# A change to a kernel

A Trainium2 kernel in raw Bass. Each change is traced through the code before it is run; then its result is given, and at the end why.

## The inputs

From the reference program:

~~~python
D_MODEL = 1024
BATCH = 1
SEQ = 512
DEPTH = 2
HEAD_DIM = 64
FOX_HEADS = 8
NSA_HEADS = 8
NSA_KV_HEADS = 2
NSA_GROUP = NSA_HEADS // NSA_KV_HEADS
CMP_BLOCK = 32
CMP_STRIDE = 16
CMP_HIDDEN = 4 * HEAD_DIM
SEL_BLOCK = 64
SEL_TOPK = 16
WINDOW = 512
Q_BLOCK = 128
ROPE_THETA = 500000.0
ROPE_DIM = HEAD_DIM // 4
D_FF = 4 * D_MODEL
RMS_EPS = 1e-6
FORGET_BIAS_INIT = 3.0
FORCE_SCORE = 1e6
NEG_BIG = -1e30
FOX_W = FOX_HEADS * HEAD_DIM
NSA_W = NSA_HEADS * HEAD_DIM
KV_W = NSA_KV_HEADS * HEAD_DIM
SPLITS = (FOX_W, FOX_W, FOX_W, FOX_HEADS, NSA_W, 6 * KV_W, 3 * NSA_HEADS, D_MODEL, D_MODEL)
D_IN = sum(SPLITS)
GRID_W = 64
ROPE_THETA_2 = 10000.0
EPS = 1e-6
PLE_DIM = 256
MLA_HEADS = 8
MLA_Q_LORA = 256
MLA_KV_LORA = 128
MLA_NOPE = 64
MLA_ROPE = 32
MLA_V = 64
GLA_HEADS = 4
GLA_DK = 64
GLA_DV = 128
GLA_GATE_RANK = 16
GLA_GATE_NORM = 16.0
GLA_CHUNK = 64
GQA_HEADS = 16
GQA_KV_HEADS = 4
GQA_HEAD_DIM = 64
N_EXPERTS = 16
EC_CAPACITY_FACTOR = 2
EXPERT_FF = 1024
def setup_inputs(seed=0):
    out = dict(first_inputs(seed))
    for name, value in second_inputs(seed + 1).items():
        if name != "x":
            out[name + "_2"] = value
    return out
def setup_inputs(seed=0):
    import zlib
    import numpy as np
    out = dict(_drawn_inputs(seed))
    spreads = {}
    factors = {'norm_mix': 5.205,
     'b_forget': 3.276,
     'cmp_pos': 8.0,
     'cmp_b1': 8.0,
     'cmp_b2': 6.051,
     'norm_mlp': 3.282,
     'mla_q_norm_2': 8.0,
     'mla_kv_norm_2': 8.0,
     'gla_gate_b_fwd_2': 8.0,
     'gla_gate_w_bwd_2': 3.178,
     'gla_gate_b_bwd_2': 8.0,
     'gla_norm_2': 8.0,
     'gqa_q_norm_2': 8.0,
     'gqa_k_norm_2': 8.0,
     'ple_gate_b_2': 8.0}
    for name, (base, spread) in spreads.items():
        noise = np.random.default_rng([zlib.crc32(name.encode()), seed]).standard_normal(out[name].shape)
        drawn = base * np.exp(spread * noise) if base else spread * noise
        out[name] = __import__('jax').numpy.asarray(drawn.astype(out[name].dtype))
    for name, factor in factors.items():
        out[name] = (out[name] * factor).astype(out[name].dtype)
    return out
~~~

## The kernel

This version passes the check below. Parts that the changes do not touch are left out, as marked.

~~~python
from contextlib import ExitStack, contextmanager
import itertools
import numpy as np
import concourse.bass as bass
from concourse import mybir
F32 = mybir.dt.float32
F32R = mybir.dt.float32r
U32 = mybir.dt.uint32
ALU = mybir.AluOpType
ACT = mybir.ActivationFunctionType
AX = mybir.AxisListType
P = 128
T = 512
TT = T // P
D = 1024
DC = D // P
BANK = 512
NB = 8
RING = 4
SLOT = 2048
SPLITS = 2
EPS = 1e-6
NEG = -1e30
HD = 64
DEPTH = 2
LEAD = -1
H1 = 8
LO = 32
COL_QA, COL_KA, COL_VA, COL_F, COL_QB = 0, 512, 1024, 1536, 1544
# ... lines 30 to 34 left out
CMP_HID = 256
ALPHA = (2.0 * DEPTH) ** 0.25
NE = 16
# ... lines 38 to 43 left out
def sbuf(nc, name, shape, dt):
    return nc.sbuf_tensor(f"{name}_{next(SERIAL)}", shape, dt)
# ... lines 46 to 48 left out
    def __init__(self, eng, sem, base=0):
        self.eng, self.sem, self.n = eng, sem, base
# ... lines 51 to 70 left out
def stage(nc, label, names, clear=()):
    bank = SEMS.banks[SEMS.now]
    SEMS["now"] ^= 1
    sems = dict(zip(names.split(), bank, strict=False))
    assert len(sems) == len(names.split())
    with nc.Block() as block:
        @block.sync
        def _(sp):
            for run in runs_of(SEMS.used):
                sp.sem_clear(run)
        yield block, Names(**sems)
    SEMS["used"] = list(sems.values()) + list(clear)
# ... lines 83 to 101 left out
    def prefetch(self, eng, tiles, n=RING):
# ... lines 103 to 107 left out
def out(rows, cols, mm, a=None, v=None, behind=0, run=None, bank=None, first=True, final=True, needs=None):
# ... lines 109 to 111 left out
def flips(C, src, dst, n=DC, halves=False):
    return Names(C=C, src=src, dst=dst, n=n, rms=None, halves=halves)
# ... lines 114 to 117 left out
    return Names(C=C, src=lambda i, j: rows[:, i, j * P:(j + 1) * P], dst=h, n=DC,
                 halves=False, rms=Names(gain=gain))
def beside(names, sp, pe, act, dve, pool, sp_after=()):
    return Names(names=names, sp=sp, pe=pe, act=act, dve=dve, pool=pool, sp_after=dict(sp_after))
IDLE_PASSES = 12
def gemm(nc, label, ps, ring, tiles, pre=0, nxt=(), lead=None, also=(), side=None, banks=NB, kept=None, begun=False, carry=None):
# ... lines 124 to 133 left out
        marks = pair(nc, ctx, f"{label}_m", [P, n_w - len(whole)]) if len(whole) < n_w else None
# ... lines 135 to 143 left out
        last = [sum(len(os) for os in outs_of[:n + 1]) for n in range(len(tiles))]
        landed, per_slot = [], [0] * RING
# ... lines 146 to 150 left out
        first = tiles[0].kc if n_w and not tiles[0].raw else 1
        assert not (begun and lead)
        parts = 0 if begun else min(4, first)
# ... lines 154 to 160 left out
        bank = [k % banks if o.bank is None else o.bank for k, o in enumerate(outs)]
        before = [max((j for j in range(k) if bank[j] == bank[k] and (outs[j].a or outs[j].v)), default=None) for k in range(len(outs))]
# ... lines 163 to 338 left out
    return out(rows, T, [m for j, k in enumerate(ks) for m in products(w[:, j, c0:c0 + rows], acts[:, k, :])], **evac)
def tm(w, acts, i, c0, cols, ks, **evac):
    return out(P, cols, [m for j, k in enumerate(ks) for m in products(acts[:, k, i * P:(i + 1) * P], w[:, j, c0:c0 + cols])], **evac)
def to(dst, eng, scale=1.0, func=ACT.Copy):
# ... lines 343 to 345 left out
def split_into(nc, label, jobs):
    with stage(nc, label, "hi_done done") as (block, s):
        @block.scalar
        def _(act):
            for src, dst, scale in jobs:
                act.activation(dst.hi, src, ACT.Copy, scale=1.0 if scale is None else scale).then_inc(s.hi_done, 1)
# ... lines 352 to 381 left out
                    dve.tensor_copy(dst, ps[:, n % NB, :]).then_inc(s.evac_v, 1)
# ... lines 383 to 389 stand in the diff
        return {"causal": (i + 1) * P, "full": T}[kind]
    def first_q(kb):
        return kb * P if kind == "causal" else 0
# ... lines 393 to 400 stand in the diff
    def bank_of(g):
        return O_BANK + (chunks_done[g] - closes(g)) % 2
    pieces = [1 if c and (g == 0 or closes(g - 1)) else 0 for g, c in enumerate(gr.cmp for gr in groups)]
    mixed_by = [sum(TT + p for p in pieces[:g + 1]) for g in range(len(groups))]
    BEGIN_PARTS = 4
    def begin_part(step):
        q = [(n + 1) * nu // (BEGIN_PARTS + 1) for n in range(BEGIN_PARTS)].index(step)
        return slice(q * SLOT // BEGIN_PARTS, (q + 1) * SLOT // BEGIN_PARTS), q + 1
    begin_at = [(n + 1) * nu // (BEGIN_PARTS + 1) for n in range(BEGIN_PARTS)] if begin else []
    last_group = len(groups) - 1 if begin else len(groups)
    begin_ready = ring.sets[ring.now][0]
    with ExitStack() as ctx:
        def sb(name, shape):
            return ctx.enter_context(sbuf(nc, f"{label}_{name}", shape, F32))
# ... lines 415 to 420 left out
        top, total, inv = (sb(n, [P, 8, 2]) for n in ("top", "total", "inv"))
# ... lines 422 to 428 left out
        with stage(nc, label, names) as (block, s):
            def landing(g, i):
# ... lines 431 to 441 stand in the diff
            @block.tensor
            def _(pe):
                def scores(u):
                    g, i = units[u]
                    n = keys(i)
                    if u >= 2:
                        pe.wait_ge(s.exped, 2 * (u - 1))
                    banks = [ps[:, S_BANK + 2 * (u % 2) + a, :] for a in range(2)]
                    more = []
# ... lines 451 to 461 stand in the diff
                    if cmp and u == 0:
                        pe.wait_ge(s.sel_made, 1)
                    for j, (a, lhsT, rhs, lo, hi) in enumerate(more):
                        mm = pe.matmul(banks[a][:, lo:hi], lhsT, rhs, start=False, stop=(j >= len(more) - 2))
                    mm.then_inc(s.scored, 1)
                def flip(u):
# ... lines 468 to 473 left out
                    for a in range(2):
                        for kb in range(n // P):
                            mm = pe.transpose(flat[:, a * n + kb * P:a * n + (kb + 1) * P], probs[:, u % (LAG + 1), a, kb * P:(kb + 1) * P], C.ident[:, :])
                    mm.then_inc(s.flipped, 1)
# ... lines 478 to 484 stand in the diff
                            pe.wait_ge(s.o_done, chunks_done[g] - closes(g) - 1)
                        if pieces[g]:
                            r = groups[g].cmp
                            for a in range(2):
# ... lines 489 to 494 stand in the diff
                    mm.then_inc(s.mixed, 1)
# ... lines 496 to 527 left out
            def _(act):
                def exponentials(u):
                    g, i = units[u]
                    n = keys(i)
                    act.wait_ge(s.maxed, u + 1)
                    if u > LAG:
                        act.wait_ge(s.flipped, u - LAG)
                    if u >= 8:
                        act.wait_ge(s.inverse, u - 7)
# ... lines 537 to 543 stand in the diff
                        return
                    act.wait_ge(s.flipped, u + 1)
                    if g >= sets:
                        act.wait_ge(s.mixed, mixed_by[g - 1] - (TT - 1 - i) if kind == "causal" else mixed_by[g - 2])
                    act.activation(*landing(g, i), ACT.Copy).then_inc(s.copied_a, 1)
                def keep(g):
                    if closes(g) and g < last_group:
                        act.wait_ge(s.mixed, mixed_by[g])
                        act.activation(oT.hi[:, groups[g].chunk, :], ps[:, bank_of(g), :], ACT.Copy).then_inc(s.o_hi, 1)
                for step in range(nu + LAG + 2 + TT):
# ... lines 554 to 561 left out
                    if step in begin_at:
                        cols, q = begin_part(step)
                        act.wait_ge(begin_ready, 16)
                        act.activation(begin.hi[:, cols], ring.slots[:, 0, cols], ACT.Copy).then_inc(s.begun_hi, 1)
# ... lines 566 to 571 left out
            def _(pool):
                for u in range(nu):
                    if cmp and u == C_SCORES + 2:
# ... lines 575 to 577 left out
                        pool.tensor_tensor(v, v, c_small[:, 1, :].unsqueeze(2).broadcast_to(shape), ALU.mult).then_inc(s.c_normed, 1)
                    g, i = units[u]
                    n = keys(i)
                    pool.wait_ge(s.inverse, u + 1)
                    for a in range(2):
                        p = probs[:, u % (LAG + 1), a, 0:n]
                        gate = groups[g].gate(a, i) if groups[g].gate else C.ones[:, 0:1]
# ... lines 585 to 587 left out
            def _(dve):
                def peaks(u):
# ... lines 590 to 595 stand in the diff
                        dve.wait_ge(s.peaked, u + 1)
                        peak = dve.tensor_tensor(top[:, u % 8, :], top[:, u % 8, :], groups[g].sharp(i), ALU.mult)
                    peak.then_inc(s.maxed, 1)
                def inverses(u):
                    g, i = units[u]
                    dve.wait_ge(s.exped, 2 * (u + 1))
                    if u >= 8:
                        dve.wait_ge(s.normed, u - 7)
                    dve.reciprocal(inv[:, u % 8, :], total[:, u % 8, :]).then_inc(s.inverse, 1)
                def take(u):
                    g, i = units[u]
                    if by_act[u]:
                        return
# ... lines 609 to 615 stand in the diff
                        dve.wait_ge(s.o_hi, chunks_done[g])
                        dve.tensor_tensor(oT.lo[:, c, :], ps[:, bank_of(g), :], oT.hi[:, c, :].bitcast(F32), ALU.subtract).then_inc(s.o_done, 1)
                v = pc[:, :, :, :, :].rearrange("p a i r n -> p (a i r) n") if cmp else None
                for step in range(nu + LAG + 2 + TT):
                    if cmp and step == 0:
                        dve.tensor_copy(cmp.sel[:, :, :], C.heads.unsqueeze(2).broadcast_to([P, H1, P])).then_inc(s.sel_made, 1)
                    u = step - LAG - 2 - (TT - 1)
                    if u >= 0 and u % TT == TT - 1:
                        keep(u // TT)
                    if step < nu:
# ... lines 626 to 633 stand in the diff
                        dve.wait_ge(s.c_scored, 1)
                        c_ps = ps[:, 6:8, :].rearrange("p a (j n) -> p (a j) n", n=32)
                        dve.tensor_reduce(c_small[:, 0, :], c_ps, AX.X, ALU.max).then_inc(s.c_max, 1)
                        dve.wait_ge(s.c_max, 1)
                        dve.tensor_tensor(v, c_ps, c_small[:, 0, :].unsqueeze(2).broadcast_to([P, 32, 32]), ALU.subtract).then_inc(s.c_less, 1)
# ... lines 639 to 660 left out
    act_chain.link(act.activation(t, t, ACT.Exp, scale=-1.0))
# ... lines 662 to 664 left out
def block1_layer(nc, ps, ring, C, x, I, l, pre, nxt):
    with ExitStack() as ctx:
        def sb(name, shape, c=ctx):
            return c.enter_context(sbuf(nc, name, shape, F32))
# ... lines 669 to 671 left out
        y_tiles, mixed_of, oT_of = mix_tiles(I, l, sga, sgb)
        y_begun = pair(nc, ctx, "y_begun", [P, SLOT])
        with ExitStack() as c2:
            kvc, qa = sb("kvc", [P, 4, T], c2), sb("qa", [P, 4, T], c2)
            kc2, vc2 = kvc[:, 0:2, :], kvc[:, 2:4, :]
            negc = c2.enter_context(sbuf(nc, "negc", [P, T], F32R))
            ka, va = (sb(n, [P, 4, T], c2) for n in ("ka", "va"))
# ... lines 679 to 684 stand in the diff
                            lambda w: [fm(w, h, 128 * j, P, range(DC), **to(dst[:, j0 + j, :], "AV"[j], scale)) for j in range(2)])
            def by_token(cols, outs):
                return tile(DC, 256, lambda slot: [(slot[:, :, a:a + w], W(w_in, DC, b, w)) for a, b, w in cols],
                            lambda w: [tm(w, h, i, 0, 256, range(DC), **to(outs[:, i, :], "AV"[i % 2])) for i in range(TT)])
            def heads(cols, evacs):
# ... lines 690 to 703 left out
            small, small_loads = compress_tables(nc, c2, I, l, (sga[0:1, 6, CMP_HID:2 * CMP_HID], sga[0:1, 7, P:P + CMP_HID]))
            tail = sb("n1_tables", [P, BANK], c2)
            side = prepare_beside(ps, C, I, fg, g, kvc, negc, (qb, ksd, kwd), sga, sgb, tail, small, small_loads)
            tiles = [columns(COL_QB + 256 * n, qb, s8, 2 * n) for n in range(2)]
# ... lines 708 to 715 left out
            tiles += [gates(dst, COL_GA + 1024 * m + 256 * n, 2 * n) for m, dst in enumerate((sga, sgb)) for n in range(4)]
            kcmp, vcmp = side.kcmp, side.vcmp
# ... lines 718 to 724 stand in the diff
                    return slice(64 * a, 64 * a + 64)
                groups = []
# ... lines 727 to 730 left out
                for c in range(4):
                    for b, kk in ((1, ksd), (2, kwd)):
                        groups.append(Names(chunk=4 + c, qk=lambda a, c=c, kk=kk: (qb[rows(a), c, :], kk[rows(a), c // 2, :]),
                                            v=lambda a, kb, c=c, b=b: vsw[:, kb, (b - 1) * 128 + c // 2 * 64:(b - 1) * 128 + c // 2 * 64 + 64],
                                            bias=None, gate=lambda a, i, c=c, b=b: g[:, i, 6 * c + 3 * a + b:6 * c + 3 * a + b + 1],
# ... lines 736 to 742 stand in the diff
            oT_of.append(h)
            w_out = residual_tiles(I["w_out"][l], mixed, DC, added(x), needs=lambda q: 8 * q + 7)
# ... lines 745 to 747 left out
QUARTERS, HOMES, IN_TURN = 4, 3, 11
# ... lines 749 to 755 left out
def feed_forward(nc, ctx, ps, ring, C, x, w_up, w_down, gain, nxt):
    def sb(name, shape):
        return ctx.enter_context(sbuf(nc, name, shape, F32))
# ... lines 759 to 763 left out
    ones, small = sb("mlp_ones", [P, P]), sb("mlp_small", [P, 4, TT])
# ... lines 765 to 785 left out
        at = number(m, n) % HOMES
# ... lines 787 to 792 left out
        at = slice(i * P, i * P + P)
# ... lines 794 to 1160 left out
def mix_tiles(I, l, sga, sgb):
# ... lines 1162 to 1173 left out
    tiles = [tile(4, 512, lambda slot, name=name, c=c: [(slot, W(I[name][l], 4, 512 * c, 512))],
# ... lines 1175 to 1178 left out
def residual_tiles(w, actT, chunks, add, row0=0, needs=None, pairwise=False):
    held, quarters = [], chunks // 4
    def piece(w, c, i, q, **more):
        return out(P, 512, [m for j in range(4) for m in products(actT[:, 4 * q + j, i * P:(i + 1) * P], w[:, j, :])],
                   bank=4 * c + i, first=(q == 0), needs=needs(q) if needs and c == 0 and i == 0 else None, **more)
# ... lines 1184 to 1201 left out
def nothing(eng, s):
    pass
# ... lines 1204 to 1214 stand in the diff
                sp.dma_start(x[:, 0, :], I["x"][0][0:P, :]).then_inc(x_in[0], 16)
                with nc.allow_non_contiguous_dma("small tables"):
# ... lines 1217 to 1222 left out
                sp.wait_ge(s.tables_in, 16 * len(tables))
            @block.scalar
            def _(act):
                act.wait_ge(s.columns_in, 16)
                act.activation(st[:, 2, 0:1], C.eps[:, :], ACT.Sqrt)
                for i in range(TT):
                    act.wait_ge(x_in[i], 16)
                    act.activation(rows[:, i, :], x[:, i, :], ACT.Square, accum_out=st[:, 0, i:i + 1]).then_inc(s.squared, 1)
# ... lines 1231 to 1237 stand in the diff
                for i in range(TT):
                    dve.wait_ge(s.std, i + 1)
                    dve.reciprocal(C.rstd[:, i:i + 1], st[:, 1, i:i + 1]).then_inc(s.rstd, 1)
                    dve.wait_ge(s.rstd, i + 1)
                    dve.tensor_scalar(rows[:, i, :], x[:, i, :], C.rstd[:, i:i + 1], None, ALU.mult).then_inc(s.scaled, 1)
def final_norm_beside(C, x, grow, gain_dram, at):
    def sp(sp, s):
        sp.dma_start(grow[:, :], gain_dram.rearrange("(a n) -> a n", a=1).broadcast_to([P, D])).then_inc(s.n_gain, 16)
    def scale(i):
# ... lines 1247 to 1251 left out
def layer_norm_beside(nc, ctx, C, x, gain_dram, bias_dram, label):
# ... lines 1253 to 1256 left out
    def sp(sp, s):
        for n, dram in enumerate((gain_dram, bias_dram)):
            sp.dma_start(rows[:, n, :], dram.rearrange("(a n) -> a n", a=1).broadcast_to([P, D])).then_inc(s.l_rows, 16)
# ... lines 1260 to 1277 left out
    def row(i, both=True):
# ... lines 1279 to 1282 left out
    def deviation(i):
        def go(act, s):
            act.wait_ge(s.l_moments, i + 1)
            act.activation(st[:, i, 2:3], st[:, i, 1:2], ACT.Sqrt, bias=C.eps[:, :]).then_inc(s.l_std, 1)
# ... lines 1287 to 1290 left out
    def sb(name, shape):
        return ctx.enter_context(sbuf(nc, name, shape, F32))
    cols = sb("ccols", [P, 32])
# ... lines 1294 to 1304 left out
PREP_BANKS = 6
# ... lines 1306 to 1340 left out
        for dst, src in ((cos, I["c_cos1"]), (sin, I["c_sin1"])):
            sp.dma_start(dst, src).then_inc(s.r_tables, 16)
    def load_small(sp, s):
        for dst, src in loads:
# ... lines 1345 to 1449 left out
        first = g[:, 0, 0:24].rearrange("p (h b) -> p h b", b=3)[:, :, 0]
# ... lines 1451 to 1473 left out
    side = beside(names, sp, {8: flip_gates, OUT_CMP: blocks_ready, OUT_GA + 1: flip_hidden, OUT_GA + 2: second_layer, OUT_GA + 4: swap_compressed},
                  {11: forget, 13: open_gates, OUT_CMP_END: gelu_ready, OUT_GA: rotations_done, OUT_GA + 3: keep_keys, OUT_GB + 4: forget_done},
                  {6: rotate(0), 7: rotate(1), 9: make_blocks, 11: rotate(2), 13: rotate(3), 15: sum_logs, OUT_GA + 1: keep_hidden, OUT_GA + 3: keep_values, OUT_GA + 7: rotate_keys},
                  pool, {3: load_small, 6: swap_pair(0), 7: swap_pair(1), 8: swap_pair(2), 9: swap_pair(3)})
    side.update(kcmp=kcmp, vcmp=vcmp, h_tm=h_tm, blk=blk, b1=b1)
    return side
def sums_norm(nc, label, ps, C, jobs, add, back, ring=None, nxt=()):
# ... lines 1481 to 1522 left out
def even_beside(nc, ctx, ps, C, I, x, ring, n_split, cq, ckv, cs, gq, gk, lr, og, small, gains, add, back):
    def sb(name, shape, dt=F32):
        return ctx.enter_context(sbuf(nc, name, shape, dt))
# ... lines 1526 to 1531 left out
    tables = [(gains[:, 0:2], I["mla_q_norm_2"][0].rearrange("(j p) -> p j", p=P)),
              (gains[:, 2:3], I["mla_kv_norm_2"][0].rearrange("(j p) -> p j", p=P)), (add[:, :, :], I["c_add2"]), (back[:, :, :], I["c_back2"])]
# ... lines 1534 to 1537 left out
    landed = 16 * len(tables)
    roots, rs = cum[0:2, 0:2, :], cs[0:2, 0, :]
    back_r = cs.hi[0:2, 1, 0:3 * P].rearrange("p (n m) -> p n m", n=3)
    squares = [first_ex[:, 0, :], first_ex[:, 1, :], spare[:, 3, :]]
# ... lines 1542 to 1551 left out
        for dst, src in tables:
# ... lines 1553 to 1649 left out
    def exponentials(*ns):
        def go(act, s):
            if ns[0] == 0:
                decays(act, s)
            for n in ns:
# ... lines 1655 to 1662 left out
                act.activation(ex[n % 2][:, 1, :], cum[:, at(c, d), :], ACT.Exp, scale=-1.0).then_inc(s.e_exped, 1)
# ... lines 1664 to 1685 left out
    def keep_a(n):
        def go(act, s):
            act.wait_ge(s.e_flipped, n + 1)
            act.activation(cum[:, at(*jobs[n]), :], ps[:, FLIP_BANK + n, :], ACT.Copy).then_inc(s.e_kept, 1)
# ... lines 1690 to 1706 left out
    side = beside(names, sp,
# ... lines 1708 to 1712 left out
                   22: keep_v(1), 24: keep_v(3)},
# ... lines 1714 to 1747 stand in the diff
                    i, d = groups[g]
                    if g:
                        pe.wait_ge(s.masked, g)
# ... lines 1751 to 1754 left out
                    mm.then_inc(s.scored, 1)
                def mix(g):
                    i, d = groups[g]
                    pe.wait_ge(s.masked, g + 1)
# ... lines 1759 to 1761 left out
                    mm.then_inc(s.mixed, 1)
                def states(i):
                    parts = [(n, c, d) for n in (2 * i, 2 * i + 1) for c in range(2) for d in range(2) if (d, n) not in ((0, 0), (1, nch - 1))]
# ... lines 1765 to 1768 left out
                    mm.then_inc(s.out_done, 1)
                for m, (step, d) in enumerate(updates):
                    n, _ = order[d][step]
                    b = (n % 2) * GC
                    if m >= 2:
                        pe.wait_ge(s.updated, m - 1)
# ... lines 1775 to 1777 left out
                    mm.then_inc(s.grown, 1)
                    if m in behind:
# ... lines 1780 to 1785 stand in the diff
                    states(i)
# ... lines 1787 to 1804 stand in the diff
                    dve.copy_predicated(att[:, d, :, :], mask[:, d, :, :].bitcast(U32),
                                        ps[:, S_BANK_G:S_BANK_G + 2, 0:256]).then_inc(s.masked, 1)
                for m, (step, d) in enumerate(updates):
                    n, to = order[d][step]
                    dve.wait_ge(s.grown, m + 1)
                    if step:
                        dve.wait_ge(s.updated, m - 1)
                    for c in range(2):
                        for a in range(2):
                            rows, cols = slice(64 * a, 64 * a + 64), slice(128 * a, 128 * a + 128)
                            last = dve.scalar_tensor_tensor(st[rows, d, c, to, cols], st[rows, d, c, n, cols],
                                                            dec[rows, c, d, n:n + 1], ps[rows, m % 2, 256 * c + 128 * a:256 * c + 128 * a + 128], ALU.mult, ALU.add)
# ... lines 1817 to 1835 stand in the diff
            tile(DC, 192, lambda slot: [(slot[:, :, 0:160], W(w_in, DC, E["ckv"], 160)), (slot[:, :, 160:192], W(w_in, DC, E["lr"], 32))], None)]
# ... lines 1837 to 1862 left out
        qh, _, _, turned = late
# ... lines 1864 to 1866 left out
        _, kh, vm, _ = late
# ... lines 1868 to 1909 left out
def even_mixer(nc, outer, ps, ring, C, I, x, mixT, og, nxt):
    w_in, w_uq, w_ukv = I["w_in_even_2"][0], I["w_uq_2"][0], I["w_ukv_2"][0]
    E = EVEN
    with ExitStack() as ctx:
        def sb(name, shape, c=ctx):
            return c.enter_context(sbuf(nc, name, shape, F32))
        perm, cos, sin = sb("perm2", [P, P], outer), sb("cos2", [P, T], outer), sb("sin2", [P, T], outer)
        kx, cs = sb("kx", [96, T], outer), pair(nc, outer, "c_split", [P, 3, T])
        tables = [(perm[:, :], I["c_perm2"]), (cos[:, :], I["c_cos2"]), (sin[:, :], I["c_sin2"])]
        with ExitStack() as c2:
            small, back = sb("e_small", [P, P], c2), sb("back2", [2, 3, P], c2)
            gains, add, gain = small[:, 0:3], small[:, 8:14].rearrange("p (n m) -> p n m", m=2), small[:, 16:16 + DC]
            cq, ckv = sb("cq", [P, 2, T], c2), sb("ckv", [P, 1, T], c2)
# ... lines 1923 to 1928 stand in the diff
                    return tile(DC, 256, lambda slot: [(slot, W(w_in, DC, c0, 256))],
# ... lines 1930 to 1933 left out
                tiles = [
# ... lines 1935 to 1940 left out
                tiles += [tokens(E[n] + 256 * m, dst[:, :, 256 * m:256 * m + 256]) for n, dst in (("gv", gv), ("gr", gr)) for m in range(2)]
                with nc.allow_non_contiguous_dma("narrow columns"):
                    gemm(nc, "ei", ps, ring, tiles, 2, lead=rms_flips(C, C.gains[2 * DEPTH], h, ring), also=tables,
# ... lines 1944 to 1950 stand in the diff
            turned = sb("turned", [P, 2, T], c2)
            w_cs += [qh, kh, vm, turned]
            gemm(nc, "uq", ps, ring, uq, RING, side=ropes_beside(nc, c2, ps, qh, kh, kx, turned, perm, cos, sin), banks=TURN_BANK)
        groups = [Names(chunk=c, qk=lambda a, c=c: (qh[:, 2 * c + a, :], kh[:, 2 * c + a, :]),
# ... lines 1955 to 1959 left out
def odd_mixer(nc, ps, ring, C, I, x, mixT, nxt, begin):
    w_in = I["w_in_odd_2"][0]
    with ExitStack() as ctx:
        def sb(name, shape, c=ctx):
            return c.enter_context(sbuf(nc, name, shape, F32))
        q, k, v, rq = sb("oq", [P, 8, T]), sb("ok", [P, 4, T]), sb("ov", [P, TT, 256]), sb("orq", [P, TT, 16])
        with ExitStack() as c2:
# ... lines 1967 to 1976 left out
            tiles = [tile(DC, 256, lambda slot: [(slot, W(w_in, DC, 1024, 256))],
# ... lines 1978 to 1987 left out
        groups = [Names(chunk=c, qk=lambda a, c=c: (q[rows(a), c, :], k[rows(a), c // 2, :]),
                        v=lambda a, kb, c=c: v[:, kb, HD * (c // 2):HD * (c // 2) + HD], bias=None, gate=None, cmp=None,
                        sharp=lambda i, c=c: rq[:, i, 2 * c:2 * c + 2]) for c in range(8)]
# ... lines 1991 to 1993 left out
    def sb(name, shape, dt=F32):
        return ctx.enter_context(sbuf(nc, name, shape, dt))
    Q_OUT, V_OUT = 2, 10
    turning = [(q[:, 0:2, :], 0), (q[:, 2:4, :], 1), (k[:, 0:2, :], None), (q[:, 4:6, :], 2), (k[:, 2:4, :], None), (q[:, 6:8, :], 3)]
    before = [sum(x.shape[1] for x, _ in turning[:n]) for n in range(len(turning) + 1)]
    small, back = sb("o_small", [P, BANK]), sb("back3", [8, 4, P])
# ... lines 2000 to 2004 left out
    gn = [I[n][0].rearrange("(d a) -> d a", a=1) for n in ("gqa_q_norm_2", "gqa_k_norm_2")]
    tables = ([(gains[64 * m:64 * m + 64, n:n + 1], gn[n]) for m in range(2) for n in range(2)]
              + [(ones[:, :], I["c_add3"]), (back[:, :, :], I["c_back3"]), (cos[:, :], I["c_cos3"]), (sin[:, :], I["c_sin3"])])
# ... lines 2008 to 2023 left out
        for dst, src in tables:
# ... lines 2025 to 2135 left out
    side = beside(names, sp,
                  {3: sum_keys(0), 4: sum_keys(2), 5: flip_keys, 6: then(spread_keys(0), sum_queries(0)), 7: spread_keys(2), 8: sum_queries(1),
                   9: sum_queries(2), V_OUT + 1: sum_queries(3)},
                  {2: square_keys, 4: root_keys, 5: split_hi, 7: root_queries(0), 9: root_queries(1), V_OUT: root_queries(2), V_OUT + 2: root_queries(3)},
                  {2: tables_in, 4: invert_keys, 5: then(split_lo, rotate(0)), 6: scale_keys(0), 7: then(scale_keys(2), rotate(1)),
                   8: then(invert_queries(0), rotate(2)), 9: then(invert_queries(1), rotate(3)), V_OUT: then(invert_queries(2), rotate(4)),
# ... lines 2142 to 2147 left out
    def sb(name, shape):
        return ctx.enter_context(sbuf(nc, f"{name}{i}", shape, F32))
# ... lines 2150 to 2321 left out
        def sb(name, shape, dt=F32):
            return ctx.enter_context(sbuf(nc, f"{name}{i}", shape, dt))
# ... lines 2324 to 2626 left out
def block2_layer(nc, ps, ring, C, x, I, i, store, nxt):
    late, w_p = {n: [] for n in ("xT", "pb", "acc")}, []
    ple = ple_tiles(I, i, late["xT"], late["pb"], C, late["acc"], w_p)
    with ExitStack() as ctx:
# ... lines 2631 to 2636 left out
        else:
# ... lines 2638 to 2640 left out
            lead = flips(C, lambda i, j: og[:, i, j * P:(j + 1) * P], mixT[:, 4:8, :], 4)
        gemm(nc, f"w_o{i}", ps, ring, w_o, RING, ple, lead, side=layer_norm_beside(nc, ctx, C, x, I["ln1_g_2"][i], I["ln1_b_2"][i], f"ln1{i}"),
             kept=begun, begun=begun is not None, carry=carry)
    with ExitStack() as ctx:
        def sb(name, shape, c=ctx):
            return c.enter_context(sbuf(nc, f"{name}{i}", shape, F32))
# ... lines 2647 to 2651 left out
        E = Names(front=front, xe=xe, sel_now=sel_now, pos_now=pos_now, aff_now=aff_now,
                  ready=[ctx.enter_context(nc.semaphore(f"ex{i}_ready{n}")) for n in range(AHEAD)], order=[I[n][i] for n in ("w1_2", "w3_2", "w2_2")])
# ... lines 2654 to 2663 left out
def build(nc, I, result, sizes=None):
    with ExitStack() as ctx:
        def sb(name, shape):
            return ctx.enter_context(sbuf(nc, name, shape, F32))
        SEMS.update(banks=[[ctx.enter_context(nc.semaphore(f"stage{a}_{n}")) for n in range(MOST_NAMES)] for a in range(2)], now=0, used=[])
# ... lines 2669 to 2672 left out
        gains = sb("gains", [P, (2 * DEPTH + 1) * DC])
# ... lines 2674 to 2680 stand in the diff
        for i in range(DEPTH):
# ... lines 2682 to 2690 left out
def swap(n, starts, half):
    m = np.zeros((n, n), np.float32)
    for a in starts:
        for j in range(half):
            m[a + half + j, a + j] = -1.0
            m[a + j, a + half + j] = 1.0
    return m
# ... lines 2698 to 2706 stand in the diff
    c["c_columns"] = np.stack([q >= CMP_BLOCK - 1, np.full(P, EPS)], 1)
    inv = np.float32(500000.0) ** (-np.arange(8, dtype=np.float32) / np.float32(8))
# ... lines 2709 to 2713 left out
    for n, rot, rows, starts, size in ((2, 32, list(range(16)) * 8, (0, 32, 64, 96), P), (3, 64, list(range(32)) * 4, (0, 64), P)):
        ax = rot // 2
        base = np.float32(10000.0) ** (-np.arange(0, ax, 2, dtype=np.float32) / np.float32(ax))
        row, col = np.arange(T) // 64, np.arange(T) % 64
# ... lines 2718 to 2750 left out
~~~

## The check

Each version is built for the chip and then run in the instruction-level simulator with its race detector on. The run must end, and the outputs must be finite and agree with the reference within bounds. A version can fail by a data race, a semaphore race, a deadlock, NaN or inf, wrong values, a read of memory that it has not written, or a refusal by the build. The simulator fills memory that was never written with NaN and refuses most reads of bytes that still belong to an earlier tile.

## Change 1, to the kernel above

~~~diff
--- before.py
+++ after.py
@@ -383,7 +383,7 @@
 S_BANK, T_BANK, O_BANK = 0, 4, 6
 LAG = 3
 C_SCORES, C_FLIP = 2, LAG + TT - 1
-def attention(nc, label, ps, C, groups, kind, oT, ring, nxt, cmp=None, scratch=None, begin=None):
+def attention(nc, label, ps, C, groups, kind, oT, ring, nxt, cmp=None, scratch=None, mask=None, begin=None):
     units = [(g, i) for g in range(len(groups)) for i in range(TT)]
     nu = len(units)
     def keys(i):
@@ -393,8 +393,10 @@
     by_act = [i in (1, 2) for _, i in units]
     def on_act(u):
         return sum(by_act[:u + 1])
+    def parts_of(u):
+        return 2 if kind == "causal" and units[u][1] == TT - 1 else 1
     def on_dve(u):
-        return u + 1 - sum(by_act[:u + 1])
+        return sum(parts_of(v) for v in range(u + 1) if not by_act[v])
     def closes(g):
         return g == len(groups) - 1 or groups[g + 1].chunk != groups[g].chunk
     chunks_done = [sum(closes(j) for j in range(g + 1)) for g in range(len(groups))]
@@ -431,11 +433,11 @@
                 n = keys(i)
                 src = ps[:, T_BANK:T_BANK + 2, :].rearrange("p b n -> p (b n)")[:, 0:2 * n]
                 return probsT[:, g % sets, :, 0:n // P, i * P:(i + 1) * P], src.rearrange("p (a k q) -> p a k q", a=2, q=P)
-            def landed(eng, u):
+            def landed(eng, u, parts=None):
                 if on_act(u):
                     eng.wait_ge(s.copied_a, on_act(u))
                 if on_dve(u):
-                    eng.wait_ge(s.copied_v, on_dve(u))
+                    eng.wait_ge(s.copied_v, on_dve(u) - (parts_of(u) - parts if parts else 0))
             @block.sync
             def _(sp):
                 ring.prefetch(sp, nxt, 2 if cmp else RING)
@@ -451,11 +453,6 @@
                     for a in range(2):
                         if groups[g].bias:
                             more.append((a, *groups[g].bias(a, n), 0, n))
-                    if kind == "causal":
-                        for half in range(2):
-                            for a in range(2):
-                                later = C.later[HD * a:HD * a + HD, :]
-                                more.append((a, later[:, P * half:P * half + P], later[:, 2 * P:], n - P + HD * half, n - P + HD * half + HD))
                     for a in range(2):
                         q, k = groups[g].qk(a)
                         mm = pe.matmul(banks[a][:, 0:n], q[:, i * P:(i + 1) * P], k[:, 0:n], start=True, stop=not more)
@@ -478,7 +475,7 @@
                 def mix(g, kb):
                     opens = g == 0 or closes(g - 1)
                     if kb == 0:
-                        landed(pe, TT * g + TT - 1)
+                        landed(pe, TT * g + TT - 1, 1)
                         if cmp and g == 0:
                             pe.wait_ge(s.c_copied, 2)
                         if opens and chunks_done[g] - closes(g) > 1:
@@ -489,6 +486,8 @@
                                 mm = pe.matmul(ps[64 * a:64 * a + 64, bank_of(g), :], cmp.v[r, :], pcT[r, a, :], start=True, stop=False)
                             mm.then_inc(s.mixed, 1)
                     q0 = first_q(kb)
+                    if parts_of(TT * g + TT - 1) > 1 and kb == TT // 2:
+                        landed(pe, TT * g + TT - 1)
                     for a in range(2):
                         mm = pe.matmul(ps[64 * a:64 * a + 64, bank_of(g), q0:T], groups[g].v(a, kb), probsT[:, g % sets, a, kb, q0:T],
                                        start=(opens and kb == 0 and not pieces[g]), stop=(closes(g) and kb == TT - 1))
@@ -537,7 +536,7 @@
                     for a in range(2):
                         act.activation(probs[:, u % (LAG + 1), a, 0:n], ps[:, S_BANK + 2 * (u % 2) + a, 0:n], ACT.Exp,
                                        bias=top[:, u % 8, a:a + 1], accum_out=total[:, u % 8, a:a + 1],
-                                       scale=groups[g].sharp(i)[:, a:a + 1] if groups[g].sharp else 1.0).then_inc(s.exped, 1)
+                                       scale=groups[g].sharp(i)[:, a:a + 1] if groups[g].sharp else 1.0 if mask is None else -1.0).then_inc(s.exped, 1)
                 def take(u):
                     g, i = units[u]
                     if not by_act[u]:
@@ -590,6 +589,13 @@
                     g, i = units[u]
                     dve.wait_ge(s.scored, u + 1)
                     b = S_BANK + 2 * (u % 2)
+                    if mask is not None:
+                        n = keys(i)
+                        for a in range(2):
+                            peak = dve.tensor_tensor_reduce(ps[:, b + a, 0:n], ps[:, b + a, 0:n], mask[:, T - n:T], -1.0, -3.0 * NEG,
+                                                            ALU.add, ALU.min, top[:, u % 8, a:a + 1])
+                        peak.then_inc(s.maxed, 1)
+                        return
                     peak = dve.tensor_reduce(top[:, u % 8, :], ps[:, b:b + 2, 0:keys(i)], AX.X, ALU.max, negate=True)
                     if groups[g].sharp:
                         peak.then_inc(s.peaked, 1)
@@ -609,7 +615,10 @@
                     dve.wait_ge(s.flipped, u + 1)
                     if g >= sets:
                         dve.wait_ge(s.mixed, mixed_by[g - 1] - (TT - 1 - i) if kind == "causal" else mixed_by[g - 2])
-                    dve.tensor_copy(*landing(g, i)).then_inc(s.copied_v, 1)
+                    dst, src = landing(g, i)
+                    step = keys(i) // P // parts_of(u)
+                    for k in range(0, keys(i) // P, step):
+                        dve.tensor_copy(dst[:, :, k:k + step, :], src[:, :, k:k + step, :]).then_inc(s.copied_v, 1)
                 def keep(g):
                     if closes(g) and g < last_group:
                         c = groups[g].chunk
@@ -626,8 +635,8 @@
                         peaks(step)
                     if 1 <= step <= nu:
                         inverses(step - 1)
-                    if step in begin_at:
-                        cols, q = begin_part(step)
+                    if step - 2 in begin_at:
+                        cols, q = begin_part(step - 2)
                         dve.wait_ge(s.begun_hi, q)
                         dve.tensor_tensor(begin.lo[:, cols], ring.slots[:, 0, cols], begin.hi[:, cols].bitcast(F32), ALU.subtract).then_inc(s.begun_lo, 1)
                     if cmp and step == C_SCORES:
@@ -679,6 +688,7 @@
             fg, qb = sb("fg", [32, T], c2), sb("qb", [P, 4, T], c2)
             ksd, kwd = (sb(n, [P, 2, T], c2) for n in ("ksd", "kwd"))
             vsw, g = sb("vsw", [P, TT, 256], c2), sb("g", [P, TT, 32], c2)
+            later = sb("later", [P, T], c2)
             s8 = HD ** -0.5
             def columns(c0, dst, scale=1.0, j0=0):
                 return tile(DC, 256, lambda slot: [(slot, W(w_in, DC, c0, 256))],
@@ -718,7 +728,7 @@
             with ExitStack() as c3:
                 lead = rms_flips(C, C.gains[2 * l], h, ring)
                 with nc.allow_non_contiguous_dma("narrow columns"):
-                    gemm(nc, "in", ps, ring, tiles, pre, lead=lead, side=side, banks=PREP_BANKS, kept=y_begun)
+                    gemm(nc, "in", ps, ring, tiles, pre, lead=lead, also=[(later[:, :], I["c_later"])], side=side, banks=PREP_BANKS, kept=y_begun)
             with ExitStack() as c3:
                 sel = c3.enter_context(sbuf(nc, "sel", [P, H1, P], F32R))
                 def rows(a):
@@ -736,7 +746,7 @@
                                             cmp=slice(32 * c, 32 * c + 32) if b == 1 else None, sharp=None))
                 cmp = Names(sel=sel, qk=lambda c, a: (qb[rows(a), c, :], kcmp[rows(a), c // 2, :]), v=vcmp,
                             gate=g[:, :, 0:24:3].rearrange("q i (r a) -> q a i r", a=2))
-                carry = attention(nc, "at", ps, C, groups, "causal", h, ring, y_tiles, cmp, kvc, begin=y_begun)
+                carry = attention(nc, "at", ps, C, groups, "causal", h, ring, y_tiles, cmp, kvc, later, begin=y_begun)
         with ExitStack() as c2:
             mixed = pair(nc, c2, "mixed", [P, DC, T])
             mixed_of.append(mixed)
@@ -1204,11 +1214,10 @@
 def opening(nc, C, x, ring, I, columns, gains, nxt):
     rows, st = norm_rows_of(ring), C.norm_st
     with ExitStack() as ctx:
-        later = ctx.enter_context(sbuf(nc, "later_f32", [P, 2 * P + HD], F32))
         cmp = ctx.enter_context(sbuf(nc, "cmp_f32", [P, TT, 32], F32))
         with stage(nc, "n0", "x_in0 x_in1 x_in2 x_in3 columns_in tables_in squared std rstd scaled copied") as (block, s):
             x_in = [s.x_in0, s.x_in1, s.x_in2, s.x_in3]
-            tables = [(C.ident[:, :], I["c_ident"]), (later[:, :], I["c_later"]), (cmp[:, :, :], I["c_cmp_neg"]), (C.heads, I["c_heads"]),
+            tables = [(C.ident[:, :], I["c_ident"]), (cmp[:, :, :], I["c_cmp_neg"]), (C.heads, I["c_heads"]),
                       (gains[:, :], I["gains"]), (C.ones[:, :], I["c_ones"][:, 0:HD])]
             @block.sync
             def _(sp):
@@ -1231,7 +1240,7 @@
                     act.wait_ge(s.squared, i + 1)
                     act.activation(st[:, 1, i:i + 1], st[:, 0, i:i + 1], ACT.Sqrt, scale=1.0 / D, bias=C.eps[:, :]).then_inc(s.std, 1)
                 act.wait_ge(s.tables_in, 16 * len(tables))
-                for dst, src in ((C.ident_r[:, :], C.ident[:, :]), (C.later[:, :], later[:, :]), (C.marks[:, :], C.heads), (C.cmp_neg[:, :, :], cmp[:, :, :])):
+                for dst, src in ((C.ident_r[:, :], C.ident[:, :]), (C.marks[:, :], C.heads), (C.cmp_neg[:, :, :], cmp[:, :, :])):
                     act.activation(dst, src, ACT.Copy).then_inc(s.copied, 1)
             @block.vector
             def _(dve):
@@ -1714,34 +1723,31 @@
                   pool, {3: load_tables})
     side.update(qg=qg, kg=kg, kut=cum[:, :, :].rearrange("p (c d) t -> p c d t", c=2), dec=dec)
     return side
-def gla(nc, ps, ring, C, I, G, v, r, og, nxt):
+def gla(nc, ps, ring, C, G, v, r, og, nxt, att, mask, gn):
     nch = T // GC
     with ExitStack() as ctx:
         def sb(name, shape, dt=F32):
             return ctx.enter_context(sbuf(nc, name, shape, dt))
         qg, kg, kut, dec = G.qg, G.kg, G.kut, G.dec
         st = ring.slots[:, :, :].rearrange("p (a b) (n e) -> p a b n e", a=2, n=nch)
-        att = sb("att", [P, 2, 2, 2 * P])
-        mask = sb("gmask", [P, 2, 2, 2 * P])
-        gn, sg, sm = sb("gnorm", [P, P]), sb("gsq", [P, TT, 512]), sb("gsm", [P, 3, TT, 4])
+        sg, sm = sb("gsq", [P, TT, 512]), sb("gsm", [P, 3, TT, 4])
         S_BANK_G, O_BANK_G = 2, 4
+        KEPT_BUSY = 6
         groups = [(i, d) for i in range(TT) for d in range(2)]
         order = [[(n, n + 1) for n in range(nch - 1)], [(n, n - 1) for n in range(nch - 1, 0, -1)]]
         updates = [(step, d) for step in range(nch - 1) for d in range(2)]
         behind = (1, 2, 4, 6, 7, 9, 11, 12)
-        with stage(nc, "gs", "small_in zeroed grown updated scored masked mixed out_done squares reduced std inverse scaled silu") as (block, s):
+        with stage(nc, "gs", "grown updated scored masked mixed out_done squares reduced std inverse silu gates_scaled") as (block, s):
             @block.sync
             def _(sp):
-                with nc.allow_non_contiguous_dma("small tables"):
-                    for d in range(2):
-                        for h in range(4):
-                            sp.dma_start(mask[:, d, h % 2, h // 2 * P:(h // 2 + 1) * P], I["c_gmask"][d]).then_inc(s.small_in, 16)
-                    sp.dma_start(gn[:, :], I["gla_norm_2"][0].rearrange("(a n) -> a n", a=1).broadcast_to([P, P])).then_inc(s.small_in, 16)
                 sp.wait_ge(s.out_done, TT)
                 ring.prefetch(sp, nxt)
             @block.gpsimd
             def _(pool):
-                pool.memset(att[:, :, :, :], 0.0).then_inc(s.zeroed, 1)
+                pool.wait_ge(s.silu, 1)
+                for i in range(TT):
+                    gate = r[:, i, :].rearrange("p (h e) -> p h e", h=4)
+                    pool.tensor_tensor(gate, gate, gn[:, :].unsqueeze(1).broadcast_to([P, 4, P]), ALU.mult).then_inc(s.gates_scaled, 1)
             @block.tensor
             def _(pe):
                 def scores(g):
@@ -1780,6 +1786,9 @@
                         scores(behind.index(m))
                         if behind.index(m):
                             mix(behind.index(m) - 1)
+                    if m < KEPT_BUSY:
+                        for _ in range(TT):
+                            pe.transpose(ps[:, O_BANK_G + TT - 1, 0:P], C.ident[:, :], C.ident[:, :])
                 mix(len(groups) - 1)
                 pe.wait_ge(s.updated, len(updates))
                 for i in range(TT):
@@ -1787,18 +1796,20 @@
             @block.scalar
             def _(act):
                 act.activation(r[:, :, :], r[:, :, :], ACT.Silu).then_inc(s.silu, 1)
-                for i in range(TT):
+                act.activation(C.norm_st[:, 2, 0:1], C.eps[:, :], ACT.Sqrt)
+                def squares(i):
                     act.wait_ge(s.out_done, i + 1)
                     act.activation(sg[:, i, :], ps[:, O_BANK_G + i, :], ACT.Square).then_inc(s.squares, 1)
+                squares(0)
+                for i in range(TT):
+                    if i + 1 < TT:
+                        squares(i + 1)
                     act.wait_ge(s.reduced, i + 1)
                     act.activation(sm[:, 1, i, :], sm[:, 0, i, :], ACT.Sqrt, scale=1.0 / 128, bias=C.eps[:, :]).then_inc(s.std, 1)
             @block.vector
             def _(dve):
                 def keep(g):
                     i, d = groups[g]
-                    if g == 0:
-                        dve.wait_ge(s.zeroed, 1)
-                        dve.wait_ge(s.small_in, 16 * 9)
                     dve.wait_ge(s.scored, g + 1)
                     if g >= 2:
                         dve.wait_ge(s.mixed, g - 1)
@@ -1817,19 +1828,20 @@
                     last.then_inc(s.updated, 1)
                     if m in behind:
                         keep(behind.index(m))
-                dve.wait_ge(s.silu, 1)
-                for i in range(TT):
+                def row_sums(i):
                     dve.wait_ge(s.squares, i + 1)
                     dve.tensor_reduce(sm[:, 0, i, :], sg[:, i, :].rearrange("p (h e) -> p h e", h=4), AX.X, ALU.add).then_inc(s.reduced, 1)
+                row_sums(0)
+                for i in range(TT):
+                    if i + 1 < TT:
+                        row_sums(i + 1)
                     dve.wait_ge(s.std, i + 1)
                     dve.reciprocal(sm[:, 2, i, :], sm[:, 1, i, :]).then_inc(s.inverse, 1)
                     dve.wait_ge(s.inverse, i + 1)
+                    dve.wait_ge(s.gates_scaled, i + 1)
                     for h in range(4):
-                        last = dve.scalar_tensor_tensor(sg[:, i, h * P:(h + 1) * P], ps[:, O_BANK_G + i, h * P:(h + 1) * P], sm[:, 2, i, h:h + 1],
-                                                        gn[:, :], ALU.mult, ALU.mult)
-                    last.then_inc(s.scaled, 1)
-                    dve.wait_ge(s.scaled, i + 1)
-                    dve.tensor_tensor(og[:, i, :], sg[:, i, :], r[:, i, :], ALU.mult)
+                        dve.scalar_tensor_tensor(og[:, i, h * P:(h + 1) * P], ps[:, O_BANK_G + i, h * P:(h + 1) * P], sm[:, 2, i, h:h + 1],
+                                                 r[:, i, h * P:(h + 1) * P], ALU.mult, ALU.mult)
 def even_tiles(I):
     w_in, E = I["w_in_even_2"][0], EVEN
     return [tile(DC, 256, lambda slot: [(slot, W(w_in, DC, E["cq"], 256))], None),
@@ -1923,6 +1935,14 @@
             gq, gk = sb("gq", [P, 2, T], c2), sb("gk", [P, 2, T], c2)
             gv, gr, lr = sb("gv", [P, TT, 512], c2), sb("gr", [P, TT, 512], c2), sb("lr", [2 * GRANK, T], c2)
             side = even_beside(nc, c2, ps, C, I, x, ring, lambda n: 4 + n, cq, ckv, cs, gq, gk, lr, og, small, gains, add, back)
+            att, mask, gn = sb("att", [P, 2, 2, 2 * P], c2), sb("gmask", [P, 2, 2, 2 * P], c2), sb("gnorm", [P, P], c2)
+            tables += [(mask[:, d, m % 2, m // 2 * P:(m // 2 + 1) * P], I["c_gmask"][d]) for d in range(2) for m in range(4)]
+            tables.append((gn[:, :], I["gla_norm_2"][0].rearrange("(a n) -> a n", a=1).broadcast_to([P, P])))
+            beside_projection = side.pool
+            def zero_first(pool, s):
+                pool.memset(att[:, :, :, :], 0.0)
+                beside_projection(pool, s)
+            side["pool"] = zero_first
             with ExitStack() as c3:
                 h = pair(nc, c3, "xT_e", [P, DC, T])
                 def tokens(c0, dst):
@@ -1944,7 +1964,7 @@
                          side=side, banks=4)
             w_cs = []
             uq = mla_tiles(w_uq, w_ukv, cs, w_cs)
-            gla(nc, ps, ring, C, I, side, gv, gr, og, uq)
+            gla(nc, ps, ring, C, side, gv, gr, og, uq, att, mask, gn)
         allot(nc, outer, mixT, "mixT0", [P, DC, T])
         qh, kh, vm = sb("qh", [96, 8, T]), sb("kh", [96, 8, T]), sb("vm", [P, TT, 512])
         with ExitStack() as c2:
@@ -2674,7 +2694,7 @@
         C = Names(gains=[gains[:, DC * n:DC * n + DC] for n in range(2 * DEPTH + 1)], ident=sb("ident", [P, P]), ones=sb("ones", [P, HD]), cmp_row=columns[:, 0:1], eps=columns[:, 1:2], rstd=columns[:, 4:8],
                   norm_st=columns[:, 8:24].rearrange("p (a t) -> p a t", a=4), heads=columns[:, 24:32],
                   **{n: ctx.enter_context(sbuf(nc, n, shape, F32R)) for n, shape in
-                     (("ident_r", [P, P]), ("later", [P, 2 * P + HD]), ("cmp_neg", [P, TT, 32]), ("marks", [P, H1]))})
+                     (("ident_r", [P, P]), ("cmp_neg", [P, TT, 32]), ("marks", [P, H1]))})
         opening(nc, C, x, ring, I, columns, gains, first_tiles(I["w_in"][0]))
         for l in range(DEPTH):
             block1_layer(nc, ps, ring, C, x, I, l, 2, first_tiles(I["w_in"][l + 1]) if l + 1 < DEPTH else even_tiles(I))
@@ -2698,9 +2718,7 @@
 def constants():
     q = np.arange(P)
     c = {"c_ident": np.eye(P), "c_ones": np.ones((P, P)), "c_heads": q[:, None] % LO == np.arange(H1)[None, :]}
-    r, row, last = q[:, None] % HD, q[None, :], q[:, None] % HD == HD - 1
-    first, second = (row == r) & ~last, np.where(last, row < HD, row == HD + r)
-    c["c_later"] = np.concatenate([first, second, np.where(last | (row[:, 0:HD] > r), NEG, 0.0)], 1)
+    c["c_later"] = np.where(np.arange(T)[None, :] - (T - P) > q[:, None], NEG, 0.0)
     end = np.arange(32) * CMP_STRIDE + CMP_BLOCK - 1
     tok = np.arange(T).reshape(TT, P).T
     c["c_cmp_neg"] = np.where(end[None, None, :] > tok[:, :, None], NEG, 0.0)
~~~

### Trace

1. The hunks, in order.
- `attention` gains `mask`; `parts_of` is 2 for causal units with i = 3; `on_dve` sums parts; `landed` takes `parts`.
- The causal `C.later` matmuls leave `scores`.
- `mix` waits on part 1 at kb 0 and on both parts at kb 2 (`copied_v`).
- The Exp scale is -1.0 when `mask` is given.
- `peaks` uses `tensor_tensor_reduce` in place on banks 0 to 3, with its accumulator into `top`, then `maxed`.
- DVE `take` splits into parts; `begin.lo` moves two steps later.
- New SBUF `later` [128, 512], loaded through `also` of gemm "in"; `opening` and `C` drop the old table; `c_later` becomes [128, 512].
- `gla`: `att`, `mask`, `gn` move to `even_mixer`; `small_in`, `zeroed`, `scaled` go; GpSimd scales `r` (`gates_scaled`); dummy transposes write bank 7; a dummy Sqrt; squares and sums run one ahead; `og` is written directly.

2. Do the `copied_v` counts match? Per causal group DVE takes i = 0 (keys 128, step 1, one copy) and i = 3 (keys 512, step 4 // 2 = 2, k = 0 and 2, two copies). on_dve is 1 at u = 0 to 2, 3 at u = 3, 4 at u = 4, 6 at u = 7, and 3(g+1) at the last unit of group g. `landed(pe, 3, 1)` waits for 3 - (2 - 1) = 2: key blocks 0 and 1 of tile 3, which `mix` reads at kb 0 and 1. At kb = 2 it waits for 3, covering blocks 2 and 3. For "full", parts_of is 1, step is 4, one copy, and the wait is on_dve - 0 as before. The call in `flip` is left out; with `parts=None` it waits for the full count. The counts agree.

3. Do the split copies collide in PSUM? With n = 512, a = 0 fills bank 4 and a = 1 bank 5; both copies are VectorE reads. After part 1 the PE writes `bank_of(g)`, 6 or 7, so no bank is shared.

4. Is the mask right? `mask[:, T - n:T]` column j is table column T - n + j, NEG where T - n + j - 384 > q, that is j - (n - 128) > q. At i = 0 this is j > q; at i = 3 it is j - 384 > q. Both are the causal diagonal of the last block. Reading the arguments as out = -(s + mask) with a min accumulator seeded at -3·NEG = 3e30, `top` = -max(s + mask). Exp then computes exp(-1·(-(s + mask)) + top) = exp(s + mask - max). Masked entries give exp(-1e30) = 0. The semantics of `tensor_tensor_reduce` are not printed, and the Trainium skill does not say; the signs are consistent under this reading.

5. Are the operands legal? One PSUM tensor input, one SBUF input, an fp32 PSUM output. The Trainium skill, "PSUM — Partial Sum Buffer", allows VectorE at most one PSUM tensor input and 4-byte PSUM writes; both hold. The next `scores` on that bank has `start=True`, so the VectorE-written bytes in the columns it writes are overwritten.

6. Is the in-place write ordered? DVE waits `scored` ≥ u + 1; ACT waits `maxed` ≥ u + 1; PE reuses the banks after `exped` ≥ 2(u - 1). The increment sits on a = 1 only, behind a = 0 in VectorE's in-order queue, the two touching banks b and b + 1 and different `top` columns. `top[:, u % 8]` was read by Exp of u - 8, which precedes `scored` u through `exped`. The chain closes.

7. Can `more` be empty now? Groups with `bias=None` have no extra matmuls; `stop=not more` becomes True and `mm` is the last q·k matmul, which carries `scored`. Sound.

8. Does the moved `begin.lo` still run? The largest step is 4·nu // 5 + 2, below nu + 9, and it waits `begun_hi` ≥ q from two steps earlier. No printed line waits on `begun_lo`.

9. Who writes `later`, `mask`, `gn`, `att` before the reads? `later` comes by `also` in "in"; `mask` and `gn` are appended to `tables`, passed as `also=tables` to "ei". The gemm lines waiting for `also` are left out. `att` is zeroed by GpSimd in stage "ei", without an increment, and first touched in stage "gs"; only the `nc.Block()` boundary inside `stage` orders that, and its behaviour is not printed. In `opening`, `16 * len(tables)` follows the list (80); any wait on `copied`, now 3, is not among the printed lines.

10. Do the dummy transposes harm bank 7? O_BANK_G + TT - 1 = 7. For m = 0 to 5 there are 24 writes to columns 0:128. `behind` gives `mix(0)` at m = 2, `mix(1)` at m = 4, `mix(2)` at m = 6; the mix for i = 3 (groups 6, 7) comes at m = 12 and after the loop. The Trainium skill, "TensorE: Matmul & The Clock Gate", states that matmuls start and end in program order, so the dummies finish first. ACT and DVE reach bank 7 only after `out_done` ≥ 4. The transposes leave identity data and set bits, so the first bank-7 matmul needs `start=True`; its flags stand in lines 1759 to 1761, left out. If four heads share one start, that start clears the whole bank's bits.

11. Is `r` ordered? ACT Silu writes it and raises `silu`; GpSimd waits, scales tile i, raises `gates_scaled`; DVE waits i + 1 before reading. The product ps·inv·(silu·gn) equals the old one up to rounding. GpSimd touches SBUF only.

12. Can the run-ahead deadlock or collide? ACT: squares 0, squares 1, std 0, squares 2, std 1, squares 3, std 2, std 3. DVE: sums 0, sums 1, finish 0, sums 2, finish 1, sums 3, finish 2, finish 3. std i needs sums i, which DVE issues before finish i - 1 at the latest; sums 2 needs squares 2, which follows std 0 only. No cycle forms. DVE reads bank 4 + i after std i, hence after squares i, while ACT reads a later bank. `og` is written with no increment, as the removed `tensor_tensor` was, and read in a later stage.

13. The dummy Sqrt writes `norm_st[:, 2, 0:1]`, which nothing printed reads. Space: `later` adds 2048 bytes, `C.later` frees 1280, and `att`, `mask`, `gn` add 8704 bytes during "ei" beside `h`; the total cannot be formed.

14. No printed line gives a fault. The open risks, by order met: a build refusal for space in "ei" or for the new reduce, then the unseen `also` waits, then the bank-7 start flag. The riskiest new access is the in-place PSUM write in `peaks`, closed by `act.wait_ge(s.maxed, u + 1)` and `pe.wait_ge(s.exped, 2 * (u - 1))`. The version is expected to pass.

Verdict before the run: it passes the check (chance of passing: 66 in 100).

### Result

The version passed the check. It also gave the right result on a Trainium2 chip.

## Why change 1 passed

A near version failed with a data race:

~~~text
PsumBankConflict: PSUM bank conflict (core 0): DVE READ(ps) and the earlier PE WRITE(ps) both use PSUM bank 2, partitions 0-31, and nothing orders them: the earlier instruction is PE instruction #7743 and engine DVE is only synchronized with PE instructions through #7739.
Prior Instruction I-14996 :  PE Matmult out=[dt.float32@ps_set+1280:[[4096, 128], [1, 128]]] in=[dt.float32@ident_4_set:[[128, 128], [1, 128]], dt.float32@ident_4_set:[[128, 128], [1, 128]]] start_tensor_calc=True stop_tensor_calc=True is_transpose=True tile_size=(128, 128) tile_position=(0, 0) 
[cut]
~~~

From that version to this one:

~~~diff
--- before.py
+++ after.py
@@ -1789,5 +1789,5 @@
                     if m < KEPT_BUSY:
                         for _ in range(TT):
-                            pe.transpose(ps[:, S_BANK_G, 2 * P:3 * P], C.ident[:, :], C.ident[:, :])
+                            pe.transpose(ps[:, O_BANK_G + TT - 1, 0:P], C.ident[:, :], C.ident[:, :])
                 mix(len(groups) - 1)
                 pe.wait_ge(s.updated, len(updates))
~~~

The riskiest new lines are the filler transposes in `gla`. They run on TensorE at the end of update steps m = 0 to 5, carry no increment and wait on nothing, so they need a bank that no other engine uses meanwhile. `ps[:, O_BANK_G + TT - 1, 0:P]` is bank 4 + 4 - 1 = 7. ScalarE reaches it in `squares(3)` after `out_done` ≥ 4, VectorE after `std` ≥ 4, and matmuls end in program order, as step 10 notes.

The near version wrote `ps[:, S_BANK_G, 2 * P:3 * P]`, bank 2, columns 256 to 383. At m = 1 the fillers follow `scores(0)`. `keep(0)` waits only for `scored` ≥ 1, then its `copy_predicated`, the only printed VectorE read of bank 2 in `gla`, reads `ps[:, S_BANK_G:S_BANK_G + 2, 0:256]`. The message fits: VectorE is synchronised through PE #7739, the identity transpose is #7743, four later, and offset 1280 = 2·512 + 256.

The columns are disjoint, but the deciding rule is per bank × quadrant, not per address. It comes from the message and from the Trainium skill, "PSUM — Partial Sum Buffer". In the passing code bank 2 is rewritten by `scores(g)` only after `pe.wait_ge(s.masked, g)`. The near version on a chip: not run.

The trace in hindsight. Step 10 decided it: bank 7, 6 × 4 = 24 fillers, other engines only after `out_done` ≥ 4. Step 14 ranked the in-place `peaks` write as riskiest, whereas the near run failed on the filler bank.

Step 4 rested on a guessed meaning of `tensor_tensor_reduce`. Steps 2, 8 and 9 and the start flag in step 10 rested on left-out lines; step 13 formed no space total. The simulator pass settles the build accepting the space and the reduce, the `also` waits, and the stage boundary after the `att` memset. The right result on the chip confirms the mask signs and the bank 7 accumulation for that run.

To carry over. When filler matmuls or transposes without semaphores are added to keep TensorE busy within a stage, check that every earlier VectorE or ScalarE access to their PSUM bank and quadrant is ordered before them, and that no later one comes until an increment on a later matmul, transpose or drain has been waited on; free columns in a busy bank are not enough.
